# A change to a kernel

A Trainium2 kernel in Tile. Each change is traced through the code before it is run; then its result is given, and at the end why.

## The inputs

From the reference program:

~~~python
D_MODEL = 1024
BATCH = 1
SEQ = 512
DEPTH = 1
DEC_BATCH = 1
DEC_SEQ = 32
PAST_LEN = 1024
CHUNK = 64
D_HEAD = 64
H_A = 6
H_B = 6
H_M = 4
D_A = H_A * D_HEAD
D_B = H_B * D_HEAD
D_M = H_M * D_HEAD
D_MIX = D_A + D_B + D_M
A_LEFT_CHUNKS = 8
A_WINDOW = A_LEFT_CHUNKS * CHUNK
REL_CLIP = 256
H_IDX = 8
D_IDX = 32
TOPK_MAX = 256
N_MEM = 256
Q_BLOCK = 128
ROPE_THETA = 10000.0
EPS = 1e-6
ATTN_SCALE = D_HEAD ** -0.5
COL_SIZES = (D_A, D_A, D_A, D_A, D_B, D_B, D_B, D_B, D_M, D_M, H_IDX * D_IDX, D_IDX, H_IDX)
IN_COLS = sum(COL_SIZES)
kernel_name = 'hymba_chunk_band_dsa_memory_step'
_drawn_inputs = setup_inputs
def setup_inputs(seed: int = 0) -> dict:
    key = jax.random.key(seed)
    ks = jax.random.split(key, 18)
    nrm = lambda k, shape, scale=1.0: jax.random.normal(k, shape, jnp.float32) * scale
    a_rows = min(A_WINDOW, PAST_LEN)
    return {
        'x_prompt': nrm(ks[0], (BATCH, SEQ, D_MODEL)),
        'x_sample': nrm(ks[1], (DEC_BATCH, DEC_SEQ, D_MODEL)),
        'mem_prompt': nrm(ks[2], (BATCH, N_MEM, D_MODEL)),
        'cache_a_k': nrm(ks[3], (DEPTH, DEC_BATCH, a_rows, H_A, D_HEAD)),
        'cache_a_v': nrm(ks[4], (DEPTH, DEC_BATCH, a_rows, H_A, D_HEAD)),
        'cache_b_k': nrm(ks[5], (DEPTH, DEC_BATCH, PAST_LEN, H_B, D_HEAD)),
        'cache_b_v': nrm(ks[6], (DEPTH, DEC_BATCH, PAST_LEN, H_B, D_HEAD)),
        'cache_b_kidx': nrm(ks[7], (DEPTH, DEC_BATCH, PAST_LEN, D_IDX)),
        'cache_mem_k': nrm(ks[8], (DEPTH, DEC_BATCH, N_MEM, H_M, D_HEAD)),
        'cache_mem_v': nrm(ks[9], (DEPTH, DEC_BATCH, N_MEM, H_M, D_HEAD)),
        'norm_mix_g': 1.0 + nrm(ks[10], (DEPTH, D_MODEL), 0.02),
        'w_in': nrm(ks[11], (DEPTH, D_MODEL, IN_COLS), D_MODEL ** -0.5),
        'rel_bias_a': nrm(ks[12], (DEPTH, H_A, 2 * REL_CLIP + 1), 0.1),
        'norm_mem_g': 1.0 + nrm(ks[13], (DEPTH, D_MODEL), 0.02),
        'w_mem_kv': nrm(ks[14], (DEPTH, D_MODEL, 2 * D_M), D_MODEL ** -0.5),
        'w_out': nrm(ks[15], (DEPTH, D_MIX, D_MODEL), D_MIX ** -0.5),
        'norm_final_g': 1.0 + nrm(ks[16], (D_MODEL,), 0.02),
    }
def setup_inputs(seed=0):
    import zlib
    import numpy as np
    out = dict(_drawn_inputs(seed))
    spreads = {}
    factors = {'cache_a_k': 2.917,
     'norm_mix_g': 2.881,
     'rel_bias_a': 8.0,
     'norm_mem_g': 2.729,
     'norm_final_g': 2.857}
    for name, (base, spread) in spreads.items():
        noise = np.random.default_rng([zlib.crc32(name.encode()), seed]).standard_normal(out[name].shape)
        drawn = base * np.exp(spread * noise) if base else spread * noise
        out[name] = __import__('jax').numpy.asarray(drawn.astype(out[name].dtype))
    for name, factor in factors.items():
        out[name] = (out[name] * factor).astype(out[name].dtype)
    return out
~~~

## The kernel

This version passes the check below. Parts that the changes do not touch are left out, as marked.

~~~python
import heapq
from contextlib import ExitStack
import concourse.bass as bass
import concourse.tile as tile
from concourse import mybir
from concourse.masks import make_identity
from concourse._compat import with_exitstack
F32 = mybir.dt.float32
F32R = mybir.dt.float32r
BF16 = mybir.dt.bfloat16
AF = mybir.ActivationFunctionType
ALU = mybir.AluOpType
AX = mybir.AxisListType
PSUM = bass.MemoryType.PSUM
P = 128
S = 512
T = 32
N = S + T
D = 1024
NM = 256
PAST = 1024
NK = 8
NT = S // P
QA, KA, VA, GA, QB, KB, VB, GB, QM, GM, QI = 0, 384, 768, 1152, 1536, 1920, 2304, 2688, 3072, 3328, 3584
EPS = 1e-6
BIG = 1e30
TAKEN = -3e38
TOPK_P = 128
TOPK_S = 256
WV = (0, 2)
START = "wxwxwxwtwwrrrrwwrmmrr"
# ... lines 32 to 38 stand in the diff
        self.ready, self.used = {}, {}
        self.boxes = {}
        self.tables = {"exp": (AF.Exp, AF.Tanh)}
        self.table = None
        self.tasks = []
        self.seq = 0
        self.margin = 0.3
        self.time = 0.0
        self.window, self.busy, self.slow = 0.0, 0.0, True
        self.warm = None
    def cost(self, eng, op, outs, ins, kw):
        if eng == "PE":
            w = 1 if ins[0].dtype in (F32R, BF16) else 2 if op == "transpose" else 4
            n = outs[0].free_size() * w / 2400.0
            if op == "matmul" and ins[0].dtype == F32R:
                return 0.003 + max(n, 0.104)
            if "tile_position" in kw:
                return 0.04 + n * (0.25 if outs[0].shape[0] == T else 0.5)
            return 0.003 + n
        n = max(x.free_size() for x in outs[:1] + ins[:1])
        chip = ins and ins[0].space != PSUM
        if eng == "DVE":
            if op == "tensor_scalar" and chip and outs[0].dtype == F32 and "accum_out" not in kw:
                return 0.13 + n / 1920.0
            return (0.13 if op == "scalar_tensor_tensor" and chip else 0.07) + n / 960.0
        if eng == "ACT":
            t = 0.05 + 0.045 * bool(chip) + n / 1200.0 + (0.19 if "accum_out" in kw else 0)
            for table, fs in self.tables.items():
                if kw.get("func") in fs and self.table != table:
                    self.table = table
                    t += 1.3
            return t
        return 0.15 + n * (0.0034 if op == "tensor_scalar" else 0.0021)
    @staticmethod
    def lag(of, to):
        if of == to or of is None:
            return 0.127 if to == "DVE" else 0.09 if to == "POOL" else 0.0
        return 0.95 if of == "SP" else 0.26 if to == "PE" else 0.2 if of == "PE" else 0.06 if of == "POOL" else 0.15
    def box(self, x):
        key = (x.tensor.name, x.ap, x.offset)
        if key not in self.boxes:
# ... lines 80 to 85 left out
            for d in range(len(shape)):
                lo.append(at // step[d])
# ... lines 88 to 102 left out
    def had(self, x, eng=None):
# ... lines 104 to 106 left out
        return max((t + (self.lag(by, eng) if eng else 0.0) for w, t, by in self.ready.get(x.tensor.name, ())
                    if all(p[0] < q[1] and q[0] < p[1] for p, q in zip(w, b))), default=0.0)
# ... lines 109 to 117 left out
    def op(self, eng, op, outs, ins, kw):
# ... lines 119 to 132 left out
        for x in outs:
# ... lines 134 to 137 left out
            w[:] = [e for e in w if not all(q[0] <= p[0] and p[1] <= q[1] for p, q in zip(e[0], b))]
            w.append((b, end, eng))
        for x in outs + ins:
            n = x.tensor.name
            self.used[n] = max(end, self.used.get(n, 0.0))
    def now(self):
        return max(self.clk["PE"], self.time)
# ... lines 145 to 148 left out
    def soon(self):
        return self.now() + 0.25
    def spawn(self, gen):
        self.push(self.now(), gen)
# ... lines 153 to 155 left out
    def task(self):
        self.time, _, gen = heapq.heappop(self.tasks)
        t = next(gen, None)
        if t is not None:
            self.push(t, gen)
    def beside(self, t):
        n = 0
        while self.tasks and self.tasks[0][0] <= max(self.now(), t) and n < 100:
            self.task()
            n += 1
    def until(self, cond):
        n = 0
        while not cond():
            self.task()
            n += 1
            assert n < 20000
    def run(self, quanta):
        for need in quanta:
            self.beside(max(self.had(x, "PE") for x in need))
    def wait(self, cond):
        while not cond():
            yield self.soon()
class Timed:
    def __init__(self, line, name, engine):
        self.line, self.name, self.engine = line, name, engine
    def __getattr__(self, op):
        fn = getattr(self.engine, op)
        def call(*args, **kw):
            out = kw["out"] if "out" in kw else args[0]
            outs = [out] + ([kw["accum_out"]] if "accum_out" in kw else [])
            if op == "activation":
                kw = dict(kw, func=args[2])
            ins = list(args if "out" in kw else args[1:]) + [x for n, x in kw.items() if n not in ("out", "accum_out")]
            ins = [x for x in ins if isinstance(x, bass.AP)]
            if self.name == "PE" and self.line.warm is not None:
# ... lines 191 to 195 left out
class Slots:
    def __init__(self, line, pool):
        self.line, self.pool = line, pool
        self.names, self.bufs = {}, {}
    def tile(self, shape, dtype, tag=None, name=None, bufs=1):
        tag = tag or name
        free = self.free(tag)
        t = self.pool.tile(shape, dtype, tag=tag, name=name, bufs=bufs)
        self.bufs[tag] = bufs
        self.names.setdefault(tag, []).append(t.tensor.name)
        self.line.ready[t.tensor.name] = [(self.line.box(t), free, None)]
        self.line.used[t.tensor.name] = free
        return t
    def free(self, tag, k=1):
        names = self.names.get(tag, [])
        i = len(names) - self.bufs.get(tag, 1) + k - 1
        return self.line.used[names[i]] if 0 <= i < len(names) else 0.0
@with_exitstack
def hybrid_step(ctx: ExitStack, tc: tile.TileContext, a: dict):
    ctx.enter_context(tc.manual_schedule())
    nc = tc.nc
    line = Line()
    V, G, A, PE, DMA = (Timed(line, n, e) for n, e in (("DVE", nc.vector), ("POOL", nc.gpsimd), ("ACT", nc.scalar),
                                                       ("PE", nc.tensor), ("SP", nc.sync)))
    def pool(stack, name, side):
        return Slots(line, stack.enter_context(tc.tile_pool(name=name, bufs=1, side=side, reuse_waits="tile")))
    cp = pool(ctx, "cp", "left")
# ... lines 223 to 225 left out
    held = {}
    def bank():
        b = min(free_banks, key=lambda b: pp.free(f"b{b}"))
        free_banks.remove(b)
        t = pp.tile([P, 512], F32, tag=f"b{b}", name="bank")
        held[t.tensor.name] = b
        return t
    def give(*tiles):
        free_banks.extend(held.pop(t.tensor.name) for t in tiles)
    def room(k=1):
        yield from line.wait(lambda: len(free_banks) >= k)
        while True:
            t = sorted(pp.free(f"b{b}") for b in free_banks)[k - 1]
            if t <= line.now():
                return
            yield t
            yield from line.wait(lambda: len(free_banks) >= k)
    def take(k):
        line.until(lambda: len(free_banks) >= k)
        return [bank() for _ in range(k)]
# ... lines 246 to 248 left out
    ka = cp.tile([P, NT, 384], F32, tag="ka", name="ka")
    va = cp.tile([P, NT, 384], F32, tag="va", name="va")
# ... lines 251 to 267 left out
    def least(out, *engines):
        now = line.now()
        return min(engines, key=lambda e: max(line.clk[e.name], now) + out.free_size() / rate[e.name])
# ... lines 271 to 287 left out
    def store_new(dst, nm):
        def when():
            yield from line.wait(lambda: nm in news)
# ... lines 291 to 300 left out
    NATURAL = {"i": (QI, 296), "ka": (KA, 384), "va": (VA, 384), "kb": (KB, 384), "qb": (QB, 384), "vb": (VB, 384)}
    TURNED = {"qa": QA, "ga": GA, "qm": QM, "gm": GM, "gb": GB}
    for nm in ("i",) + EARLY + LATE:
        if nm in NATURAL:
            c0, n = NATURAL[nm]
            parties.append((nm, len(w_list), n))
            w_cols(w_in, c0, c0 + n)
        elif nm in ("mk", "mv"):
# ... lines 309 to 320 left out
    used = {"next": 0, "done": 0}
# ... lines 322 to 324 left out
    def w_load():
        party = {p + j for _, p, _ in parties for j in range(NK // 2)}
        for i, (w, k, nk, lo, hi) in enumerate(w_list):
            yield from line.wait(lambda: allowed[0] > i and len(split) > i - 4 and (i - 4 not in party or i - 4 in met))
            yield wp.free("raw")
            raw = wp.tile([P, nk, hi - lo], F32, tag="raw", name="raw", bufs=4)
            DMA.dma_start(raw, w[k * P:(k + nk) * P, lo:hi].rearrange("(k p) n -> p k n", p=P))
            raws.append(raw)
    def w_split():
        at = {}
        for i in range(len(w_list)):
            far = i >= n_in + 3 and i % 2
            yield from line.wait(lambda: len(raws) > i and (not far or wq))
            pw, n = (rp, 4) if i < 4 else (wq[0], 2) if far else (wp, 3)
            mine = at.setdefault(n, [])
            yield from line.wait(lambda: len(mine) < n or used["done"] > mine[-n])
            mine.append(i)
            raw = raws[i]
            yield max(line.at(raw), pw.free("wl"))
# ... lines 344 to 348 left out
            split.append((wh, wl))
    def w_next(using=1):
        used["done"] = used["next"] + 1 - using
        line.until(lambda: len(split) > used["next"])
        used["next"] += 1
        return split[used["next"] - 1]
    def w_sample():
        for nm, i, n in parties:
            yield from line.wait(lambda: len(raws) > i + 1 and x_done[0] > 1)
# ... lines 358 to 360 left out
            for j in (0, 2):
                yield from line.wait(lambda: len(raws) > i + j + 1 and x_done[0] > j + 1)
# ... lines 363 to 368 left out
            if nm in ("kb", "vb"):
                yield from line.wait(lambda: 0 in over)
            out = (cp.tile([T, 384], F32, tag={"kb": "kaS", "vb": "vaS"}.get(nm, nm + "S"), name=nm + "S") if nm != "i"
# ... lines 372 to 377 left out
            yield from line.wait(lambda: NT in normed)
# ... lines 379 to 381 left out
            if nm in ("kb", "qb"):
# ... lines 383 to 396 left out
    def evict(acc, made, done, then, r0=None):
        for i in range(len(acc)):
            yield from line.wait(lambda: made[0] > i and (r0 is None or r0 + i in normed))
            yield max(line.at(acc[i]) - 0.1, 0 if r0 is None else line.at(rs[:, r0 + i:r0 + i + 1]))
            done(i, acc[i])
            give(acc[i])
        if then is not None:
            then()
    def group_n(xh, xl, n, tiles, done, then, r0, there):
        acc = take(tiles)
        made = [0]
        line.spawn(evict(acc, made, done, then, r0))
        for c in range(NK // 2):
            w = w_next()
            line.until(lambda: there[0] > c)
# ... lines 412 to 415 left out
    def group_t(done, then=None):
# ... lines 417 to 419 left out
        line.spawn(evict(acc, made, lambda j, p: done(slice(j * H, (j + 1) * H), p[:, 0:H]), then))
# ... lines 421 to 441 left out
    mTh = [cp.tile([P, 4, NM], F32R, tag=n, name="mTh") for n in ("qb", "vb")]
    mTl = [cp.tile([P, 4, NM], F32R, tag=n, name="mTl") for n in ("kb", "gate1")]
    gT = [cp.tile([P, NK], F32, name=n) for n in ("g_mix", "g_mem")]
    x_raw, x_done, m_raw, m_done, rows_in = [], [0], [], [0], []
    def x_load():
        c = len(x_raw)
        yield from line.wait(lambda: x_done[0] > c - 3)
# ... lines 449 to 452 left out
        x_raw.append(t)
    def m_load():
# ... lines 455 to 457 left out
        m_raw.append(t)
# ... lines 459 to 461 left out
        V.scalar_tensor_tensor(l, raw, g, f(h), op0=ALU.mult, op1=ALU.subtract)
    def x_split():
        for c in range(NK // 2):
            yield from line.wait(lambda: len(x_raw) > c)
# ... lines 466 to 471 left out
            G.tensor_tensor(xF[:, k, :], t[:, :, S:N], gT[0][:, k].unsqueeze(2).broadcast_to([P, 2, T]), op=ALU.mult)
            x_done[0] += 1
    def m_split():
        for k in range(NK):
            yield from line.wait(lambda: len(m_raw) > k // 4)
            t = m_raw[k // 4][:, k % 4, :]
            yield max(line.at(t, gT[1]), line.clk["ACT"])
            yield from part(mTh[k // 4][:, k % 4, :], mTl[k // 4][:, k % 4, :], t, gT[1][:, k:k + 1])
            m_done[0] += k % 2
    def rows_load():
        i = len(rows_in)
        src = a["x_prompt"] if i < NT else a["x_sample"] if i == NT else a["mem_prompt"]
        r0 = i * P if i < NT else 0 if i == NT else (i - NT - 1) * P
        n = T if i == NT else P
        if i <= NT:
            yield from line.wait(lambda: len(normed) > i - 2)
            t = rp.tile([P, D], F32, tag="nat", name="nat", bufs=2)
        else:
            t = cp.tile([P, D], F32, tag=("rank", "gate0")[i - NT - 1], name="nat")
        DMA.dma_start(t[:n], src[r0:r0 + n, :])
        rows_in.append(t)
    def norms():
        for i in range(NT + 1 + NM // P):
            yield from line.wait(lambda: len(rows_in) > i)
            n = T if i == NT else P
            t = rows_in[i]
            yield max(line.at(t), line.clk["ACT"])
            junk = (rp if i <= NT else cp).tile([P, D], BF16, tag="junk" if i <= NT else "q0", name="junk")
            A.activation(junk[:n], t[:n], AF.Square, scale=D ** -0.5, accum_out=ss[:n, i:i + 1])
            yield line.at(ss[:n, i:i + 1]) - 0.2
            G.tensor_scalar(ss[:n, i:i + 1], ss[:n, i:i + 1], EPS, None, op0=ALU.add)
            G.tensor_tensor(rs[:n, i:i + 1], ss[:n, i:i + 1], nhalf[:n], op=ALU.pow)
            G.tensor_scalar(r16[:n, i:i + 1], rs[:n, i:i + 1], 1.0 / 16, None, op0=ALU.mult)
            normed.add(i)
    def spread():
        yield from line.wait(lambda: NT in normed)
        yield line.at(rs)
        yield from room()
        p = bank()
        for t in range(NT):
            PE.transpose(p[:, t * P:(t + 1) * P], rs[:, t:t + 1].broadcast_to([P, P]), ident)
        either(rb[:, 0:S], p)
        give(p)
        yield from room()
        p = bank()
        PE.transpose(p[:, 0:T], rs[0:T, NT:NT + 1].broadcast_to([T, P]), ident[:T, :T])
# ... lines 518 to 524 stand in the diff
    G.memset(nhalf, -0.5)
    A.activation(m8[:, 0:1], nhalf, AF.Copy)
    idle = bank()
    def warm(until):
        fill, line.warm = line.warm, None
        while until - line.clk["PE"] > WARM:
            PE.matmul(idle[:, 0:P], ident, ident, start=True, stop=True)
        line.warm = fill
    line.warm = warm
    line.spawn(w_load())
    for g in (w_split(), w_sample(), x_split(), norms(), m_split(), spread()):
        line.spawn(g)
    def start():
        for what in START:
            if what == "w":
                allowed[0] += 1
                yield from line.wait(lambda: len(raws) >= allowed[0])
            elif what == "x":
                yield from x_load()
            elif what == "r":
                yield from rows_load()
            elif what == "m":
                m_load()
            elif what == "t":
                load_tables(32)
        DMA.dma_start(gT[1], a["norm_mem_g"])
        allowed[0] = len(w_list)
    G.memset(mb0, 0.0)
    G.memset(mb0[0:64, 64:128], BIG)
    ctab = {}
    for nm in ("cos32", "sin32", "cos64", "sin64"):
        d = int(nm[3:])
        tp = ro if d == 64 else ix
        ctab[nm] = tp.tile([P, NT, d], F32, name=nm)
        ctab[nm + "S"] = tp.tile([T, d], F32, name=nm + "S")
    def load_tables(d):
        for nm in (f"cos{d}", f"sin{d}"):
            DMA.dma_start(ctab[nm], a[nm][0:S].rearrange("(t p) d -> p t d", p=P))
            DMA.dma_start(ctab[nm + "S"], a[nm][S:N])
        def scale():
            for t in range(NT):
                yield from line.wait(lambda: t in normed)
# ... lines 567 to 570 left out
                over[d, t] = True
# ... lines 572 to 580 left out
        V.tensor_tensor(o2, v2, sv, op=ALU.mult)
# ... lines 582 to 587 left out
    def i_done(t, acc):
# ... lines 589 to 594 left out
        yield from line.wait(lambda: t in normed)
# ... lines 596 to 601 left out
        indexed.append(t)
    def index_group():
        acc = take(NT)
        for c in range(NK // 2):
            w = w_next()
            line.until(lambda: x_done[0] > c)
# ... lines 608 to 612 left out
    line.spawn(start())
    line.run(index_group())
    line.warm = None
    give(idle)
    ipx = ExitStack()
    ip = identR = None
    def index():
        nonlocal ip, identR
        yield from line.wait(lambda: len(indexed) == NT and NT in normed)
        p1.close()
        ip = pool(ipx, "ip", "right")
        identR = ip.tile([P, P], F32R, name="identR")
        V.tensor_copy(identR, ident)
        for g in (index_sample(), index_prompt(), picks()):
            line.spawn(g)
        load_tables(64)
    def stack4(dst, src, hi_slots, lo_slots):
        n = dst.shape[1]
        rows = dst.shape[0]
        b = src.unsqueeze(2).broadcast_to([rows, n, 2, 32])
        rounded(dst[:, :, hi_slots, :], b)
        tsub(V, dst[:, :, lo_slots, :], b, f(dst)[:, :, hi_slots, :])
    KQ = (slice(0, 2), slice(2, 4))
    QQ = (slice(0, 4, 2), slice(1, 4, 2))
    def stk(of, n=8):
        return ip.tile([P, n, 4, 32], F32R, tag="stk" + of, name="stk", bufs=2 if of == "P" else 1)
    def flat(t, i):
        return t[:, i, :, :].rearrange("p s d -> p (s d)")
    def relu_of(ps_, n, of):
        r = ip.tile([P, 512], F32, tag="r" + of, name="r", bufs=3 if of == "P" else 2)
        A.activation(r[:, 0:n], ps_[:, 0:n], AF.Relu)
        return r
    scored_to = [0]
    def picks():
        for t in range(1, NT):
            yield from line.wait(lambda: scored_to[0] >= t)
            y = ysel[t]
            for _ in range(TOPK_P // 8):
                yield line.idle(V)
# ... lines 652 to 658 stand in the diff
        kst = stk("P")
        stack4(kst[:, 0:NT], rot[:, :, 8, :], *KQ)
        qst = {1: stk("P")}
        stack4(qst[1], rot[:, 1, 0:8, :], *QQ)
        yield line.at(kst)
        yield from room()
        p = bank()
        for t in range(NT):
            PE.transpose(p[:, t * P:(t + 1) * P].bitcast(F32R), flat(kst, t), identR)
        KS = ip.tile([P, S], F32R, name="KS")
        rounded(KS, p)
        give(p)
        for t in range(1, NT):
            n = P * (t + 1)
            yield line.at(qst[t])
            QS = ip.tile([P, 8, P], F32R, tag="QS", name="QS", bufs=2)
            for i in range(2):
                yield from room()
                p = bank()
                for j in range(4):
                    PE.transpose(p[:, j * P:(j + 1) * P].bitcast(F32R), flat(qst[t], 4 * i + j), identR)
                either(QS[:, 4 * i:4 * i + 4, :], p.rearrange("p (j c) -> p j c", j=4))
                give(p)
            if t + 1 < NT:
                qst[t + 1] = stk("P")
                stack4(qst[t + 1], rot[:, t + 1, 0:8, :], *QQ)
            yield line.at(QS)
            y = ysel[t]
            for h in range(8):
                yield max(ip.free("rP") - 0.3, line.idle(A))
                yield from room()
                p = bank()
                PE.matmul(p[:, 0:n], QS[:, h, :], KS[:, 0:n], start=True, stop=True)
                r = relu_of(p, n, "P")
                give(p)
                if h == 0:
                    V.tensor_scalar(y, r[:, 0:n], wI[:, t, 0:1], None, op0=ALU.mult)
                else:
# ... lines 697 to 699 left out
        over["index"] = True
    def index_sample():
# ... lines 702 to 704 left out
        yield from line.wait(lambda: "i" in news)
# ... lines 706 to 709 left out
        qsS = stk("S")
# ... lines 711 to 736 left out
        for k0, n in ((0, 512), (512, 512), (1024, T)):
# ... lines 738 to 740 left out
            for g in range(2):
                p = bank()
                PE.matmul(p[:, 0:n], QSs[:, g * P:(g + 1) * P], KSs[:, k0:k0 + n], start=True, stop=True)
                rs.append(relu_of(p, n, "S"))
# ... lines 745 to 763 left out
        over["index_s"] = True
# ... lines 765 to 773 left out
    def sample_choice():
# ... lines 775 to 777 left out
        V.tensor_scalar(dig, dig, 5, None, op0=ALU.logical_shift_right)
# ... lines 779 to 784 left out
        def passed(of, bias, least_, scale=1.0):
            yield line.at(bias)
            A.activation(junkS, of, AF.Sign, bias=bias, accum_out=s_)
# ... lines 788 to 794 left out
        def flips(of):
            V.tensor_scalar(flp, of, 31, None, op0=ALU.arith_shift_right)
            V.tensor_scalar(flp, flp, -1, 0x7fffffff, op0=ALU.bitwise_xor, op1=ALU.bitwise_and)
        V.memset(thr, 0)
        V.tensor_scalar(neg, dig, 30, None, op0=ALU.logical_shift_left)
        flips(neg)
        V.tensor_tensor(neg, neg, flp, op=ALU.bitwise_xor)
# ... lines 802 to 815 left out
        yield from line.wait(lambda: count["scored"] >= NT)
        rank = cp.tile([P, NKS], F32, tag="rank", name="rank")
        work = rank[:, 0:HS]
        V.scalar_tensor_tensor(neg, thr, 0, flp, op0=ALU.bitwise_or, op1=ALU.bitwise_xor)
# ... lines 820 to 822 left out
        V.tensor_scalar(junkS, ysS, t, None, op0=ALU.is_gt, op1=ALU.add, accum_out=c)
# ... lines 824 to 829 left out
        V.tensor_tensor(m, m, tr_, op=ALU.min)
        V.tensor_scalar(c, c, float(TOPK_S), 1.0, op0=ALU.is_ge, op1=ALU.subtract)
        V.scalar_tensor_tensor(m, c, 3.4e38, m, op0=ALU.mult, op1=ALU.add)
        V.tensor_tensor(t, t, m, op=ALU.max)
        yield line.idle(V)
        V.tensor_scalar(junkS, ysS, t, None, op0=ALU.is_gt, op1=ALU.add, accum_out=c)
# ... lines 836 to 838 left out
        V.scalar_tensor_tensor(rank, ysS, t, rank, op0=ALU.is_equal, op1=ALU.mult)
        V.memset(cut, 2048.5)
        V.scalar_tensor_tensor(tr_, digf, 1024.0, cut, op0=ALU.mult, op1=ALU.subtract)
# ... lines 842 to 850 left out
        V.tensor_scalar(ysS, ysS, t, BIG, op0=ALU.is_le, op1=ALU.mult)
        yield line.idle(V)
        V.scalar_tensor_tensor(ysS, rank, cut, ysS, op0=ALU.is_le, op1=ALU.mult)
        over["choice"] = True
    line.spawn(index())
    def project(nm, dst, out_p, out_s):
        def done(t, acc):
            if nm in ("kb", "qb"):
                rope(dst[:, t, :].rearrange("p (h d) -> p h d", d=64), acc[:, 0:384], P, 6, 64,
                     ctab["cos64"][:, t, :], ctab["sin64"][:, t, :])
            else:
                scaled(dst[:, t, :], acc[:, 0:384], rs[:, t:t + 1])
        def finish():
            if out_p:
                store_rows(a[out_p], dst)
                store_new(a[out_s], nm)
            over[nm] = True
        return group_n(xTh, xTl, 384, NT, done, finish, 0, x_done)
    gated = set()
    def gate(nm):
        m, i = "abm".index(nm[1]), int(nm[2])
        def rest(g):
            yield from line.wait(lambda: ap is not None and left["tg"] > 0)
            left["tg"] -= 1
            yield line.at(g) - 0.2
            t = ap.tile([P, N // 2], F32, tag="tg", name="tg", bufs=2)
            A.activation(t, g, AF.Tanh, scale=0.5)
            yield line.at(t) - 0.2
            if least(g, V, G) is V:
                V.scalar_tensor_tensor(g, t, 1.0, g, op0=ALU.add, op1=ALU.mult)
            else:
                G.tensor_tensor(t, t, g, op=ALU.mult)
                G.tensor_tensor(g, t, g, op=ALU.add)
            left["tg"] += 1
            left[m] -= 1
            if left[m] == 0:
                gated.add(m)
        def done(sl, p):
            g = gates[m][:, i, sl]
            V.tensor_tensor(g, p, rb[:, sl], op=ALU.mult)
            line.spawn(rest(g))
        return group_t(done)
    left = {0: 6, 1: 6, 2: 4, "tg": 2}
    def queries(nm):
        qT, i = queried["abm".index(nm[1])], int(nm[2])
        def done(sl, p):
            V.scalar_tensor_tensor(qT[:, i, sl], p, -0.125, rb[:, sl], op0=ALU.mult, op1=ALU.mult)
        return group_t(done, lambda: over.update({nm: True}))
    def memory(nm, dst, out):
        def done(t, acc):
            scaled(dst[:, t, :], acc[:, 0:256], rs[:, NT + 1 + t:NT + 2 + t])
        def finish():
# ... lines 903 to 913 stand in the diff
                    queried[m] = cp.tile([P, n, N], F32, tag=f"q{m}", name="queried")
            if nm[0] == "g":
                line.run(gate(nm))
            elif nm[0] == "q" and nm != "qb":
                line.until(lambda: "rb" in over)
                line.run(queries(nm))
# ... lines 920 to 927 stand in the diff
        nk = nn + (T if kn is not None else 0)
        if kn is not None:
            yield line.at(kn)
            yield from room()
            p = bank()
            for hp, k in enumerate(kt):
                PE.transpose(p[:, hp * T:(hp + 1) * T], kn[:, hp * P:(hp + 1) * P], ident[:T, :T])
            for hp, k in enumerate(kt):
                either(k[:, nn:nk], p[:, hp * T:(hp + 1) * T])
            give(p)
        yield line.at(qT, *kt)
        yield from room(3)
        o_ps = bank()
        for g0 in range(0, nh, 4):
            hs = list(range(g0, min(g0 + 4, nh)))
            rows = T * len(hs)
            z = zin(g0, rows)
            yield line.at(z)
            if mix == 0:
                V.tensor_scalar(z[0:rows], z[0:rows], -1.0, None, op0=ALU.mult)
            st = cp.tile([P, 8], F32, tag="stS", name="stS", bufs=2)
            np_ = 0
            for k0 in range(0, nk, 512):
                n = min(512, nk - k0)
                yield from room()
                sc = bank()
                for j, h in enumerate(hs):
                    r = 64 * (h % 2)
                    PE.matmul(sc[T * j:T * j + T, 0:n], qT[r:r + 64, h // 2, -T:], kt[h // 2][r:r + 64, k0:k0 + n], start=True, stop=True,
                              tile_position=(r, T * j))
                if mix != 2:
                    V.tensor_tensor_reduce(z[0:rows, k0:k0 + n], in0=sc[0:rows, 0:n], in1=z[0:rows, k0:k0 + n],
                                           scale=1.0, scalar=3e38, op0=ALU.add,
                                           op1=ALU.min, accum_out=st[0:rows, np_:np_ + 1])
                    src = z
                    give(sc)
                else:
                    V.tensor_reduce(st[0:rows, 0:1], sc[0:rows, 0:n], axis=AX.X, op=ALU.min)
# ... lines 966 to 978 left out
            for k0 in range(0, nk, 512):
# ... lines 980 to 982 left out
                for i, b in enumerate(range(k0, min(k0 + 512, nk), P)):
                    w = min(P, nk - b)
                    PE.transpose(p[0:w, i * rows:(i + 1) * rows], z[0:rows, b:b + w], ident[0:rows, 0:rows])
                    bw.append((b // P, i, w))
# ... lines 987 to 1007 left out
        yield from line.wait(lambda: mix in gated)
# ... lines 1009 to 1012 left out
        V.scalar_tensor_tensor(ov, o_ps[:, 0:m * T].rearrange("p (m c) -> p m c", m=m), 0.5, gates[mix][:, :, S:N],
# ... lines 1014 to 1017 left out
        over[mix] = True
    def load_cache(tags, nb, src):
        out = []
        for i, tag in enumerate(tags):
            yield cp.free(tag)
            c = cp.tile([P, nb, src.shape[1]], F32, tag=tag, name="cache")
            DMA.dma_start(c, src[i * nb * P:(i + 1) * nb * P, :].rearrange("(b p) c -> p b c", p=P))
            out.append(c)
        return out
    def sample_a():
        yield from line.wait(lambda: all(n in over for n in ("qa0", "qa1", "qa2", "mk", "mv")) and "ka" in news and "va" in news)
        kt = cp.tile([P, 3, N], F32, tag="gate1", name="keysA")
        DMA.dma_start(kt[:, :, 0:S], a["cache_a_k"].rearrange("(m p) n -> p m n", p=P))
        t = cp.tile([P, 3 * S], F32, tag="qb", name="tmpA")
        z = t[:, 0:N]
        cav = yield from load_cache(("vb",), 4, a["cache_a_v"])
# ... lines 1034 to 1036 left out
        yield from sample(0, 6, 4, [kt[:, m, :] for m in range(3)], cav, queried[0], news["ka"], news["va"],
                          (t[:, N:N + S], t[:, N + S:]), zin)
    def sample_m():
        yield from line.wait(lambda: all(n in over for n in ("qm0", "qm1", "mk", "mv")))
        t = cp.tile([P, 6 * NM], F32, tag="kb", name="cacheM")
        ckv = t[:, 0:4 * NM].rearrange("p (b c) -> p b c", b=4)
        for i, nm in enumerate(("cache_mem_k", "cache_mem_v")):
# ... lines 1044 to 1048 left out
    oT = [None] * 3
    ap = oax = None
    p2 = ExitStack()
    def attention():
        nonlocal ap, oax
        yield from line.wait(lambda: all(n in over for n in ("index", "index_s", "ka", "va")) and NT + NM // P in normed)
# ... lines 1055 to 1057 left out
        oT[0] = oax.tile([P, 3, S], F32R, name="oAh"), oax.tile([P, 3, S], F32R, name="oAl")
# ... lines 1059 to 1062 left out
    def split_k(src, w, sub):
        k = ap.tile([P, 2, S], F32R, tag="k", name="k")
# ... lines 1065 to 1070 left out
    def split_q(src, scale, sub):
        q = ap.tile([P, 2, S], F32R, tag="q", name="q")
        l = ap.tile([P, S], F32R, tag="ql", name="ql")
        for e, r in enumerate(HEADS):
            rounded(q[r, e, :], src[r], scale)
        for e, r in enumerate(HEADS):
            yield line.at(q[r, e, :]) - 0.3
            if scale == 1.0:
                tsub(sub, l[r], src[r], f(q)[r, e, :])
            else:
                sub.scalar_tensor_tensor(l[r], src[r], scale, f(q)[r, e, :], op0=ALU.mult, op1=ALU.subtract)
            least(l[r], V, G).tensor_copy(q[HEADS[1 - e], e, :], f(q)[r, e, :])
        return q, l
    def turned_pair(nat, hp, then):
        w = nat.shape[1] * P
        yield line.at(nat[:, :, hp * P:(hp + 1) * P])
        yield from room()
        p = bank()
        for t in range(nat.shape[1]):
            PE.transpose(p[:, t * P:(t + 1) * P], nat[:, t, hp * P:(hp + 1) * P], ident)
        out = yield from then(p[:, 0:w], w)
        give(p)
        return out
    def keys_of(nat, hp):
        return turned_pair(nat, hp, lambda p, w: split_k(p, w, V))
    def both(*gens):
        out = [None] * len(gens)
        def go(i, g):
            out[i] = yield from g
        for i, g in enumerate(gens):
            line.spawn(go(i, g))
        yield from line.wait(lambda: all(out))
        return out
    def scores(outs, pair, t, n):
        (q, l), (k,) = pair.q, pair.k
# ... lines 1106 to 1113 left out
    places = dict(PLACES)
    class Pair:
        def __init__(self, m, hp, prep, v):
            self.m, self.hp, self.prep, self.v = m, hp, prep, v
            self.q = self.needs = None
        def finish(self, o_ps, sl):
            n = sl.stop - sl.start
            h, l = oT[self.m]
            yield line.at(o_ps) - LAG
            o = ap.tile([P, P], F32, tag="o", name="o", bufs=2)
            V.scalar_tensor_tensor(o[:, 0:n], o_ps[:, 0:n], 0.5, gates[self.m][:, self.hp, sl], op0=ALU.mult,
                                   op1=ALU.mult)
            give(o_ps)
            yield line.at(o) - LAG
            rounded(h[:, self.hp, sl], o[:, 0:n])
            yield line.at(h)
            tsub(G, l[:, self.hp, sl], o[:, 0:n], f(h)[:, self.hp, sl])
    class Masked:
        def __init__(self, pair, t, subtrahend):
            self.pair, self.t, self.sub, self.n = pair, t, subtrahend, P * (t + 1)
# ... lines 1134 to 1136 left out
        def begin(self):
# ... lines 1138 to 1140 left out
            scores([x[:, 0:self.n] for x in sc], self.pair, self.t, self.n)
# ... lines 1142 to 1183 left out
        def mix(self, pts, o):
            last = self.n // P - 1
            for b in range(last + 1):
                for e in range(2):
                    c = (2 * self.pair.hp + e) * 64
                    PE.matmul(o[64 * e:64 * e + 64, 0:P], self.pair.v()[:, b, c:c + 64],
                              pts[e][:, b * P:(b + 1) * P], start=(b == 0), stop=(b == last), tile_position=(0, 64 * e))
    class Memory(Masked):
        def __init__(self, pair, t, w):
            self.pair, self.t, self.n, self.w = pair, t, NM, w
            self.sl = slice(t * P, (t + 1) * P)
            self.narrow = True
        def score(self, sc):
            for e in range(2):
                yield line.at(sc[e]) - LAG
                V.tensor_reduce(self.st[:, e:e + 1], sc[e][:, 0:NM], axis=AX.X, op=ALU.min)
            for e in range(2):
                yield line.at(self.st[:, e:e + 1]) - LAG
                self.exp(e, sc[e][:, 0:NM])
                give(sc[e])
    units = []
    count = {"scored": 0, "turned": 0, "mixed": 0, "done": 0}
    def attend(i):
        u = units[i]
        pair = u.pair
        zs = [j for j in range(i) if units[j].w == u.w]
        yield from line.wait(lambda: not zs or count["turned"] > zs[-1])
        if pair.q is None:
            yield from line.wait(pair.needs)
            pair.q, pair.k = yield from pair.prep()
        yield line.at(*pair.q, *pair.k)
        yield from room(2)
        sc = u.begin()
        count["scored"] += 1
        if i + 1 < len(units):
            line.spawn(attend(i + 1))
        yield from u.score(sc)
        yield from u.norm()
        w, k = (4, 1) if u.narrow else (u.w, 2)
        yield from line.wait(lambda: count["turned"] >= i and places[w] >= k)
# ... lines 1224 to 1230 stand in the diff
        u.mix(pts, o)
        places[w] += k
        count["mixed"] += 1
        yield from pair.finish(o, u.sl)
        count["done"] += 1
    def upto(n):
        return lambda: count["done"] >= n
    nbs = {}
    def biases():
        for h in range(6):
            yield from line.wait(lambda: count["scored"] >= 4 * (h // 2 - 1) + 1 if h > 1 else True)
            if h % 2 == 0:
                t = cp.tile([P, 2, S], F32, tag="rank", name="nb") if h == 0 else oax.tile([P, 2, S], F32, tag="oM" + "hl"[h // 4], name="nb")
            nb = t[:, h % 2, :]
            DMA.dma_start(nb, a["bias_p"][:, h, :])
            if h % 2:
                yield line.at(t)
                V.tensor_scalar(t, t, -1.0, None, op0=ALU.mult)
                yield line.at(t) - 0.2
                G.memset(t[0:64, :, S - 64:S], BIG)
# ... lines 1251 to 1256 stand in the diff
        units += [Masked(pair, t, lambda e, t, n, hp=hp: nbs[2 * hp + e][:, S - n:S]) for t in range(NT)]
    for hp in range(2):
        pair = Pair(2, hp, lambda hp=hp: both(split_q(queried[2][:, hp, 0:S], 1.0, G), keys_of(mk, hp)), lambda: mv)
# ... lines 1260 to 1275 stand in the diff
    line.until(upto(n_am))
# ... lines 1277 to 1283 stand in the diff
        DMA.dma_start(xr[t], a["x_prompt"][t * P:(t + 1) * P, :])
    DMA.dma_start(xr[NT], a["x_sample"])
    def sample_b():
# ... lines 1287 to 1296 stand in the diff
        yield from line.wait(lambda: "choice" in over and all(n in news for n in ("kb", "qb", "vb")))
        z2 = cp.tile([P, NKS], F32, tag="rank", name="z2")
        V.tensor_copy(z2[0:2 * T], ysS[0:2 * T])
        yield from room()
        qbS = sp.tile([P, 3, T], F32, name="qbS")
        p = bank()
        for hp in range(3):
            PE.transpose(p[:, hp * T:(hp + 1) * T], news["qb"][:, hp * P:(hp + 1) * P], ident[:T, :T])
        rounded(qbS, p[:, 0:3 * T].rearrange("p (m c) -> p m c", m=3), -0.125)
        give(p)
        yield from sample(1, 6, 8, [t[:, 0:NKS] for t in kt], cbv, qbS, news["kb"], news["vb"],
                          pts + [kt[2][:, NKS:]],
                          lambda g0, rows: z2 if g0 else ysS)
    line.spawn(sample_b())
    def out_part(parts, c0, n, done, order):
        ws = [w_next(1 + i) for i in range(len(parts))]
        for t in order:
            acc, = take(1)
            for i, ((m, k0, nk, p0, pn), (wh, wl)) in enumerate(zip(parts, ws)):
                o = acc[:, p0:p0 + pn]
                yield (wh, wl) + ((oS[:, k0:k0 + nk, :],) if t == NT else
                                  tuple(x[:, :, t * P:(t + 1) * P] for x in oT[m]))
                for k in range(nk):
                    st = k == 0 and (i == 0 or parts[i - 1][3] != p0)
                    en = k == nk - 1 and (i == len(parts) - 1 or parts[i + 1][3] != p0)
                    if t == NT:
                        for w in (wh, wl):
                            PE.matmul(o[0:2 * T], oS[:, k0 + k, :], w[:, k, :], start=(st and w is wh),
                                      stop=(en and w is wl))
                    else:
                        h, l = oT[m]
                        hh, ll = h[:, k, t * P:(t + 1) * P], l[:, k, t * P:(t + 1) * P]
                        PE.matmul(o, hh, wh[:, k, :], start=st, stop=False)
                        PE.matmul(o, ll, wh[:, k, :], start=False, stop=False)
                        PE.matmul(o, hh, wl[:, k, :], start=False, stop=en)
            line.spawn(evict([acc], [1], lambda _, p, t=t: residual(t, p, c0, n), lambda t=t: done(t)))
    def residual(t, acc, c0, n):
        x = xr[t][:, c0:c0 + n]
        for r in ((0, T) if t == NT else (0,)):
            V.tensor_tensor(x, acc[r:r + x.shape[0], 0:n], x, op=ALU.add)
    for c0 in range(0, D, 256):
        line.run(out_part(((0, 0, 3, 0, 256), (2, 6, 2, 0, 256)), c0, 256, lambda t: None, (0, 1, 2, 3, NT)))
    line.until(lambda: 1 in over and count["done"] == len(units))
# ... lines 1340 to 1365 left out
    for c0 in range(0, D, 512):
        line.run(out_part(((1, 3, 3, 0, 256), (1, 3, 3, 256, 256)), c0, 512, lambda t, c0=c0: line.spawn(settle(t, c0)),
# ... lines 1368 to 1370 left out
_OUTS = [
    ("y_prompt", (S, D), (1, S, D)), ("y_sample", (T, D), (1, T, D)),
    ("new_a_k_p", (S, 384), (1, 1, S, 6, 64)), ("new_a_v_p", (S, 384), (1, 1, S, 6, 64)),
    ("new_b_k_p", (S, 384), (1, 1, S, 6, 64)), ("new_b_v_p", (S, 384), (1, 1, S, 6, 64)),
    ("new_b_kidx_p", (S, 32), (1, 1, S, 32)),
# ... lines 1376 to 1380 left out
def _layout(inputs):
    import numpy as np
    two_d = {
        "x_prompt": (S, D), "x_sample": (T, D), "mem_prompt": (NM, D), "cache_a_v": (S, 384), "cache_b_v": (PAST, 384),
        "cache_mem_v": (NM, 256), "w_in": (D, 3880), "w_mem_kv": (D, 512), "w_out": (D, D), "norm_final_g": (D,),
    }
    turned = {
        "cache_a_k": (S, 384), "cache_b_k": (PAST, 384), "cache_b_kidx": (PAST, 32), "cache_mem_k": (NM, 256),
        "norm_mix_g": (NK, P), "norm_mem_g": (NK, P),
    }
    arrays = {n: np.ascontiguousarray(np.asarray(inputs[n]).reshape(s)) for n, s in two_d.items()}
    arrays.update((n, np.ascontiguousarray(np.asarray(inputs[n]).reshape(s).T)) for n, s in turned.items())
# ... lines 1393 to 1395 left out
    d = np.clip((S - P) + np.arange(P)[:, None] - np.arange(S)[None, :], -256, 256) + 256
    arrays["bias_p"] = np.ascontiguousarray(table[:, d].transpose(1, 0, 2))
    d = np.clip(S + np.arange(T)[:, None] - np.arange(N)[None, :], -256, 256) + 256
    arrays["bias_s"] = np.ascontiguousarray(table[:, d].reshape(6 * T, N))
    pos = np.concatenate([np.arange(S), PAST + np.arange(T)]).astype(np.float32)
# ... lines 1401 to 1407 left out
def _build(arrays):
# ... lines 1409 to 1411 left out
    for name, v in arrays.items():
        args[name] = nc.dram_tensor(f"in_{name}_dram", v.shape, mybir.dt.from_np(v.dtype), kind="ExternalInput").ap()
    for i, (name, shape, _) in enumerate(_OUTS):
# ... lines 1415 to 1418 left out
def kernel(**inputs):
# ... lines 1420 to 1422 left out
    r = _run(nc, [{f"in_{k}_dram": v for k, v in arrays.items()}], core_ids=[0])
    return tuple(r.results[0][f"out_{i}_dram"].reshape(full) for i, (_, _, full) in enumerate(_OUTS))
~~~

## The check

Each version is built for the chip and then run in the instruction-level simulator with its race detector on. The run must end, and the outputs must be finite and agree with the reference within bounds. A version can fail by a data race, a semaphore race, a deadlock, NaN or inf, wrong values, a read of memory that it has not written, or a refusal by the build. The simulator fills memory that was never written with NaN and refuses most reads of bytes that still belong to an earlier tile. Tile gives a tile its slot at its first write; tiles of one tag take their slots in the order in which the code first writes them, while other ready work may be reordered; a deadlock over slots is found when the kernel is built.

## Change 1, to the kernel above

~~~diff
--- before.py
+++ after.py
@@ -32,7 +32,7 @@
 LAG = 0.2
 WARM = 0.7
 EARLY = ("ka", "va", "mk", "mv", "qa0", "qa1", "qa2", "ga0", "ga1", "ga2", "qm0", "qm1", "gm0", "gm1")
-LATE = ("gb0", "kb", "gb1", "qb", "gb2", "vb")
+LATE = ('kb', 'qb', 'gb0', 'gb1', 'gb2', 'vb')
 class Line:
     def __init__(self):
         self.clk = dict.fromkeys(("PE", "DVE", "ACT", "POOL", "SP", "DMA"), 0.0)
@@ -518,7 +518,12 @@
         either(rb[:, S:N], p[:, 0:T])
         give(p)
         over["rb"] = True
-    over = {}
+    class DD(dict):
+        def __setitem__(self,k,v):
+            dict.__setitem__(self,k,v); print('FLAG',k,round(line.now()) if isinstance(k,(str,int)) else '')
+        def update(self,d):
+            for k,v in d.items(): self[k]=v
+    over = DD()
     DMA.dma_start(gT[0], a["norm_mix_g"])
     line.until(lambda g=x_load(): next(g, 1) == 1)
     make_identity(nc, ident)
@@ -652,7 +657,6 @@
                 V.max(m8, y)
                 V.match_replace(out=y, in_to_replace=m8, in_values=y, imm_value=TAKEN)
             V.tensor_scalar(y, y, 0.9 * TAKEN, BIG, op0=ALU.is_gt, op1=ALU.mult)
-        yield from line.wait(lambda: "kb" in over and "qb" in over and "vb" in over)
         over["picks"] = True
     def index_prompt():
         store_rows(a["new_b_kidx_p"], rot[:, :, 8, :])
@@ -903,11 +907,14 @@
             store_rows(a[out], dst)
             over[nm] = True
         return group_n(mTh, mTl, 256, NM // P, done, finish, NT + 1, m_done)
+    natural = {"ka": ka, "va": va}
     def projections(order):
         for nm in order:
             m = "abm".find(nm[1])
             if nm[0] in "qg" and nm != "qb" and gates[m] is None:
                 line.until(lambda: NT + NM // P in normed and (m == 0 or m_done[0] == NK // 2))
+                if m == 1:
+                    line.until(lambda: 0 in over)
                 n = (3, 3, 2)[m]
                 gates[m] = cp.tile([P, n, N], F32, tag=f"gate{m}", name="gate")
                 if m != 1:
@@ -920,8 +927,11 @@
             elif nm[0] == "m":
                 line.run(memory(nm, mk if nm == "mk" else mv, f"new_mem_{nm[1]}_p"))
             else:
+                if nm not in natural:
+                    line.until(lambda: (2 if nm == "kb" else 0) in over)
+                    natural[nm] = cp.tile([P, NT, 384], F32, tag=nm, name=nm)
                 of = f"new_{nm[1]}_{nm[0]}"
-                line.run(project(nm, {"ka": ka, "va": va}.get(nm) or of_b[nm], None if nm == "qb" else of + "_p", of + "_s"))
+                line.run(project(nm, natural[nm], None if nm == "qb" else of + "_p", of + "_s"))
     def sample(mix, nh, nb, kt, cv, qT, kn, vn, pts, zin):
         kt0 = (0, 3, 6)[mix]
         nn = nb * P
@@ -1224,7 +1234,8 @@
         places[w] -= k
         pts = yield from u.turn()
         count["turned"] += 1
-        yield from line.wait(lambda: count["mixed"] >= i and count["done"] >= i - 1 and oT[pair.m] is not None and pair.m in gated)
+        yield from line.wait(lambda: count["mixed"] >= i and count["done"] >= i - 1 and oT[pair.m] is not None
+                             and pair.m in gated and (pair.m != 1 or "vb" in over))
         yield line.at(*pts)
         yield from room()
         o = bank()
@@ -1251,6 +1262,8 @@
                 nbs.update({h - 1: t[:, 0, :], h: t[:, 1, :]})
         yield from line.wait(lambda: count["scored"] >= 12)
         oT[2] = oax.tile([P, 2, S], F32R, tag="oMh", name="oMh"), oax.tile([P, 2, S], F32R, tag="oMl", name="oMl")
+        yield from line.wait(lambda: count["mixed"] >= 12)
+        oT[1] = cp.tile([P, 3, S], F32R, tag="ka", name="oBh"), cp.tile([P, 3, S], F32R, tag="va", name="oBl")
     for hp in range(3):
         pair = Pair(0, hp, lambda hp=hp: both(split_q(queried[0][:, hp, 0:S], 1.0, G), keys_of(ka, hp)), lambda: va)
         pair.needs = lambda hp=hp: 2 * hp + 1 in nbs and f"qa{hp}" in over
@@ -1260,16 +1273,13 @@
         pair.needs = lambda hp=hp: f"qm{hp}" in over and "mk" in over and "mv" in over
         units += [Memory(pair, t, 2 + t % 3) for t in range(NT)]
     n_am = len(units)
-    of_b = {}
     for hp in range(3):
-        pair = Pair(1, hp, lambda hp=hp: both(turned_pair(of_b["qb"], hp, lambda p, w: split_q(p, -0.125, V)), keys_of(of_b["kb"], hp)),
-                    lambda: of_b["vb"])
-        pair.needs = lambda: "picks" in over
+        pair = Pair(1, hp, lambda hp=hp: both(turned_pair(natural["qb"], hp, lambda p, w: split_q(p, -0.125, V)), keys_of(natural["kb"], hp)),
+                    lambda: natural["vb"])
+        pair.needs = lambda: all(n in over for n in ("picks", "kb", "qb"))
         units += [Masked(pair, t, lambda e, t, n: (mb0 if t == 0 else ysel[t])[:, 0:n]) for t in range(NT)]
     line.spawn(attention())
     projections(EARLY)
-    line.until(lambda: 0 in over and 2 in over)
-    of_b.update((nm, cp.tile([P, NT, 384], F32, tag=nm, name=nm)) for nm in ("kb", "qb", "vb"))
     projections(LATE)
     line.until(lambda: 1 in gated and all(n in over for n in ("kb", "qb", "vb")))
     rox.close()
@@ -1277,7 +1287,6 @@
     xpx.close()
     ob = pool(ctx, "ob", "left")
     wq.append(pool(ctx, "wq", "left"))
-    oT[1] = (ob.tile([P, 3, S], F32R, name="oBh"), ob.tile([P, 3, S], F32R, name="oBl"))
     xr = [ob.tile([P, D], F32, name=f"xr{t}") for t in range(NT - 1)]
     xr += [cp.tile([P, D], F32, tag="gate2", name="xr3"), cp.tile([T, D], F32, tag="q2", name="xrS")]
     for t in range(NT):
@@ -1287,10 +1296,7 @@
         sp = pool(p2, "sp", "right")
         kt = [sp.tile([P, NKS], F32, name="keysB")]
         pts = [cp.tile([P, S], F32, tag=tag, name="ptS") for tag in ("mk", "mv")]
-        for tag in ("ka", "va"):
-            yield cp.free(tag)
-            t = cp.tile([P, 3 * S], F32, tag=tag, name="keysB")
-            kt.append(t)
+        kt += [ob.tile([P, 3 * S], F32, name="keysB") for _ in range(2)]
         for m, t in enumerate(kt):
             DMA.dma_start(t[:, 0:PAST], a["cache_b_k"][m * P:(m + 1) * P, :])
         cbv = yield from load_cache(("gate0", "q0"), 4, a["cache_b_v"])
~~~

### Trace

1. The hunks in diff order.
 - `LATE` becomes kb, qb, gb0, gb1, gb2, vb; this reorders `w_list` and changes the start indices in `parties`.
 - `over` becomes a dict subclass that prints.
 - `picks` loses its wait on kb, qb, vb.
 - `projections` waits `0 in over` before tag `gate1`, and allocates kb, qb, vb (tags of those names) on demand.
 - `attend` adds a `"vb" in over` wait for mix 1.
 - `biases` waits `count["mixed"] >= 12`, then sets `oT[1]` on cp tags `ka` and `va`.
 - B's `Pair` reads `natural`, and its needs become picks, kb, qb.
 - The joint wait on 0 and 2 and the `of_b` allocation go.
 - The two `ob` tiles oBh and oBl go.
 - `sample_b` takes two keysB tiles from `ob` in place of cp tags `ka` and `va`.

2. `LATE`. One loop, `for nm in ("i",) + EARLY + LATE`, builds `w_list`, and `projections(LATE)` consumes the same tuple, so load order and `w_next` order still match. Could kb now starve? Its loads wait on `i - 4 not in party or i - 4 in met`. The four entries before kb's come from the end of EARLY (gm0, gm1), which is not in the printed NATURAL table. The qb loads wait for kb's entries in `met`; kb's sample party waits `0 in over` before its output tile, and so does the qb allocation. Mix 0 needs only EARLY work and the attention start. No cycle shows.

3. `DD`. `over[d, t] = True` has a tuple key and prints an empty string; the keys 0, 1, 2 and strings print `round(line.now())`, a float rounded. `over.update({nm: True})` goes through the new `update`. Membership tests are untouched. Only text is added.

4. Tags `gate1`, `kb`, `qb`, `vb`. The removed wait was `0 in over and 2 in over`. The last earlier holders: cacheM in `kb` (sample_m), tmpA in `qb`, caches in `vb`, keysA in `gate1` (sample_a). Replacements: kb waits `2 in over`; qb and vb wait 0; a mix 1 gate waits 0 through `if m == 1`. `over[mix] = True` ends `sample`, so every earlier reader has been issued before a new tile's first write. Each tag is covered.

5. `picks` and B's pairs. Who supplies kb and qb before `turned_pair` reads them? `pair.needs` now lists both, and `finish` sets `over[nm]` after the evictions. The values in vb are first read in `u.mix`, after the added `"vb" in over`. `gates[1]` is read in `Pair.finish`, after `pair.m in gated`. Those reads all have a preceding write.

6. `oT[1]` on tags `ka`, `va`. Units 0 to 11 are the three A pairs times four tiles. `places[w] += k; count["mixed"] += 1` follows `u.mix`, the last reader of `va`; `keys_of(ka, hp)` comes before scoring. At 12 mixed all those reads are issued, and the stores were spawned in `finish`. Size: 3 * 512 * 4 = 6144 bytes against 4 * 384 * 4 = 6144. Before any B unit mixes, `oT[pair.m] is not None` holds it back. Sound.

7. `sample_b`'s keys. The line is `kt += [ob.tile([P, 3 * S], F32, name="keysB") for _ in range(2)]`. Space: two removed tiles of 6144 bytes, at most two new ones of 6144, so no growth. But which slot does each get? `Slots.tile` does `tag = tag or name` with `bufs=1`. Both calls pass name keysB and no tag, so both carry tag `keysB` in pool `ob` with one slot. The old lines passed distinct tags, `ka` and `va`; `kt[0]` is in pool `sp` and does not share.

8. The run of that tag. `for m, t in enumerate(kt): DMA.dma_start(t[:, 0:PAST], ...)`: m=0 writes `sp`'s tile; m=1 is the first write of `kt[1]` and takes the slot; m=2 is the first write of `kt[2]` and needs the same slot. It may go only once `kt[1]` is released, which depends on all of its accessors. In `sample`, `kt[1]` is written by `either(k[:, nn:nk], ...)` and read by the score matmuls of heads 2 and 3 (`kt[h // 2]`), group g0=0, chunks 0, 512 and 1024. All are issued after the DMA of m=2.

9. Might it still untangle, since heads 4 and 5, which read `kt[2]`, come only in group g0=4? Taken narrowly, the first group's score matmuls need `kt[0]` and `kt[1]` only. But three queues are held behind the blocked write.
 - SP: every DMA after m=2 queues there, including both `load_cache` tiles of cbv and the later `w_load` raw tiles for `w_out`.
 - The engine of `either(kt[2][:, nn:nk], ...)`: that write needs the slot as well, and the instructions after it on that engine stop.
 - PE: between the key transposes and the first scores come `yield line.at(qT, *kt)` and `yield from room(3)`, during which the main line runs `out_part`, and B units may still issue. Those matmuls need weights split from raw tiles behind the blocked DMA, or banks evicted by the blocked engine.

10. The scores are issued after such PE work, so PE stands at a matmul waiting for SP or the copying engine, those wait for the keysB slot, and the slot waits for the scores further down PE. `tc.manual_schedule()` keeps each engine's instructions in the order written, so the scores cannot overtake. The exact interleaving rests on the modelled times, but three DMAs of 512 KiB leave a wide gap.

11. `out_part` reading `oT[1]` comes after `1 in over and count["done"] == len(units)`, so it closes.

12. Weighing. The reordering and on-demand tags hold by their waits. The certain fault is two live keysB tiles on one slot: the second's first write waits for the first's last reads, issued later and behind work that waits on it. The forecast is a slot deadlock, most likely reported when the kernel is built.

Verdict before the run: it deadlocks (chance of passing: 4 in 100).

### Result

The version deadlocked.

~~~text
DeadlockException: Deadlock detected!
Tile keysB_4017 (needed by I-4039, InstTensorCopy from kernel.py::194) is waiting for a slot of tag 'keysB' (without tag= or offset=, a tile's tag is its name) of pool 'ob' (bufs=1); all of that tag's slots are held by keysB_4016.
If the tiles on a line above must be live at the same time, raise bufs= for their tag or give some of them another tag.
  line 1428, in kernel: nc = _build(arrays)
  line 1422, in _build: with tile.TileContext(nc) as tc:
~~~

## Trying a fix

Steps 7 and 8 found it: the untagged `keysB` tiles share the one slot of pool `ob`, so `keysB_4017` (InstTensorCopy I-4039) waits for `keysB_4016`. Both stay live through the scores; the repair must supply a second slot, here through distinct tags.

~~~diff
--- before.py
+++ after.py
@@ -1297,5 +1297,5 @@
         kt = [sp.tile([P, NKS], F32, name="keysB")]
         pts = [cp.tile([P, S], F32, tag=tag, name="ptS") for tag in ("mk", "mv")]
-        kt += [ob.tile([P, 3 * S], F32, name="keysB") for _ in range(2)]
+        kt += [ob.tile([P, 3 * S], F32, tag=f"keysB{i}", name="keysB") for i in range(2)]
         for m, t in enumerate(kt):
             DMA.dma_start(t[:, 0:PAST], a["cache_b_k"][m * P:(m + 1) * P, :])
~~~

Tags `keysB0` and `keysB1` give each tile its own slot, so neither first write waits for the other's readers. Pool `ob` then holds 2 * 6144 bytes of keys per partition, what `oBh` and `oBl` took there before, beside the three `xr` tiles. The remaining risk is a fault in the reordered `LATE` work or in `oT[1]` on tags `ka` and `va` that the deadlock hid; their waits appear sufficient. Chance of passing: 88 in 100.

The patched version passed the check.

The run confirms that two tags in `ob` end the deadlock, and no second fault showed; the patched version was not run on a chip. The patch cures the fault, adds no order and gives up no part of the change. `bufs=2` on the same line, the other way that the message offers, would also give a second slot; it was not run. The `LATE`, `over` and `oT[1]` hunks passed together; none was tested alone.

## Why change 1 failed

`Slots.tile` sets `tag = tag or name` with `bufs=1`, and a slot is released only after every accessor of its holder; the message itself states that an untagged tile's tag is its name. The last readers of `kt[1]`, the score matmuls of heads 2 and 3, are issued after the first writes of `kt[2]`, so the code needs both tiles at once. Before change 1 the distinct cp tags `ka` and `va` protected the pair. The `LATE` and `over` hunks do not bear on the slot.

On a chip. The build stops while the instructions are being ordered, so no program exists and nothing reaches a chip.

The trace in hindsight. The forecast was right, and steps 7 and 8 decided it. Recounted: 3 * 512 * 4 = 6144 bytes and 4 * 384 * 4 = 6144 bytes hold.

Step 2 is unconfirmed in part: its words "The four entries before kb's come from the end of EARLY (gm0, gm1)" depend on left-out lines for the entry counts. The patched version, which keeps that `LATE` order, did pass. Step 8 takes the DMA of m=2 for the blocked write; the message names a TensorCopy, so the DMA's place is not confirmed. Steps 9 and 10 guess the queue chain; the message does not print it. Step 12's forecast is confirmed: the deadlock was found during the build; its words "behind work that waits on it" rest on the same guess as steps 9 and 10. Step 5 is wrong that the values in vb are first read in `u.mix`: `store_rows(a[out_p], dst)` in `finish` reads them earlier, after the evictions, so its conclusion stands.

To carry over. Tiles of one pool that take their slots by tag and must be live together need a slot each: distinct tags, or a `bufs` that covers them. Here an untagged tile's tag is its name, and `bufs` is 1 unless the call gives it, so a comprehension that repeats one name makes tiles that share one slot.
